# A change to a kernel

A Trainium2 kernel in Tile. Each change is traced through the code before it is run; then its result is given, and at the end why.

## The inputs

From the reference program:

~~~python
D_MODEL = 1024
BATCH = 1
SEQ = 512
DEPTH = 2
SSM_HEAD_DIM = 64
SSM_HEADS = D_MODEL // SSM_HEAD_DIM
SSM_WIDTH = SSM_HEADS * SSM_HEAD_DIM
SSM_GROUPS = 2
SSM_STATE = 128
SSM_CONV = 7
SSM_CHUNK = 128
ATTN_HEAD_DIM = 64
ATTN_HEADS = D_MODEL // ATTN_HEAD_DIM
ATTN_KV_HEADS = ATTN_HEADS // 4
ATTN_WIDTH = ATTN_HEADS * ATTN_HEAD_DIM
KV_WIDTH = ATTN_KV_HEADS * ATTN_HEAD_DIM
WINDOW = 128
ATTN_BLOCK = 128
KEY_SPAN = ATTN_BLOCK + 2 * WINDOW
REL_BUCKETS = 32
REL_MAX_DIST = 128
MIX_WIDTH = SSM_WIDTH + ATTN_WIDTH
D_FF = 256 * ((8 * D_MODEL // 3 + 255) // 256)
FFN_CONV = 3
NORM_EPS = 1e-6
BC_WIDTH = SSM_GROUPS * SSM_STATE
CONV_CH = SSM_WIDTH + 2 * BC_WIDTH
Z_END = SSM_WIDTH
XBC_END = Z_END + CONV_CH
DT_END = XBC_END + 2 * SSM_HEADS
Q_END = DT_END + ATTN_WIDTH
K_END = Q_END + KV_WIDTH
IN_COLS = K_END + KV_WIDTH
kernel_name = "hymba_ssd_swa_convffn_encoder"
_drawn_inputs = setup_inputs
def setup_inputs(seed: int = 0) -> dict:
    key = jax.random.key(seed)
    ks = jax.random.split(key, 20)
    f32 = jnp.float32
    def nrm(k, shape, scale):
        return jax.random.normal(k, shape, f32) * scale
    dt0 = jnp.exp(jax.random.uniform(ks[6], (DEPTH, 2, SSM_HEADS), f32,
                                     math.log(1e-3), math.log(1e-1)))
    return {
        "x": nrm(ks[0], (BATCH, SEQ, D_MODEL), 1.0),
        "rel_bias": nrm(ks[1], (REL_BUCKETS, ATTN_HEADS), 0.5),
        "norm1_w": 1.0 + nrm(ks[2], (DEPTH, D_MODEL), 0.05),
        "w_in": nrm(ks[3], (DEPTH, D_MODEL, IN_COLS), D_MODEL ** -0.5),
        "conv_w": nrm(ks[4], (DEPTH, SSM_CONV, CONV_CH), SSM_CONV ** -0.5),
        "conv_b": nrm(ks[5], (DEPTH, CONV_CH), 0.01),
        "dt_bias": dt0 + jnp.log(-jnp.expm1(-dt0)),
        "a_log": jnp.log(jax.random.uniform(ks[7], (DEPTH, 2, SSM_HEADS), f32, 1.0, 16.0)),
        "d_skip": 1.0 + nrm(ks[8], (DEPTH, SSM_HEADS), 0.1),
        "ssm_norm_w": 1.0 + nrm(ks[9], (DEPTH, SSM_WIDTH), 0.05),
        "attn_sink": nrm(ks[10], (DEPTH, ATTN_HEADS), 0.5),
        "w_out": nrm(ks[11], (DEPTH, MIX_WIDTH, D_MODEL), MIX_WIDTH ** -0.5),
        "norm2_w": 1.0 + nrm(ks[12], (DEPTH, D_MODEL), 0.05),
        "w_up": nrm(ks[13], (DEPTH, D_MODEL, 2 * D_FF), D_MODEL ** -0.5),
        "ffn_conv_w": nrm(ks[14], (DEPTH, FFN_CONV, D_FF), FFN_CONV ** -0.5),
        "ffn_conv_b": nrm(ks[15], (DEPTH, D_FF), 0.01),
        "w_down": nrm(ks[16], (DEPTH, D_FF, D_MODEL), D_FF ** -0.5),
        "final_norm_w": 1.0 + nrm(ks[17], (D_MODEL,), 0.05),
    }
def setup_inputs(seed=0):
    import zlib
    import numpy as np
    out = dict(_drawn_inputs(seed))
    spreads = {}
    factors = {'conv_b': 3.829, 'attn_sink': 8.0, 'ffn_conv_b': 8.0}
    for name, (base, spread) in spreads.items():
        noise = np.random.default_rng([zlib.crc32(name.encode()), seed]).standard_normal(out[name].shape)
        drawn = base * np.exp(spread * noise) if base else spread * noise
        out[name] = __import__('jax').numpy.asarray(drawn.astype(out[name].dtype))
    for name, factor in factors.items():
        out[name] = (out[name] * factor).astype(out[name].dtype)
    return out
~~~

## The kernel

This version passes the check below. Parts that the changes do not touch are left out, as marked.

~~~python
from contextlib import ExitStack
import concourse.bass as bass
import concourse.tile as tile
from concourse import mybir
from concourse._compat import with_exitstack
F32 = mybir.dt.float32
F32R = mybir.dt.float32r
AF = mybir.ActivationFunctionType
ALU = mybir.AluOpType
PSUM = bass.MemoryType.PSUM
DRAM = bass.MemoryType.DRAM
P = 128
L = 512
NT = L // P
D = 1024
KT = D // P
DEPTH = 2
GROUPS = 2
GH = 8
HD = 64
SSM_W = 1024
X0 = 1024
# ... lines 23 to 28 left out
NKV = 4
FF = 2816
FT = FF // P
SPAN = 384
NEG = -1.0e30
EPS = 1e-6
LAG = 2
TAIL = 3
WBUF = 3
RBUF = 3
RATE_A = 1.2
RATE_S = 1.4
# ... lines 41 to 64 left out
):
    nc = tc.nc
    mm, turn128 = nc.tensor.matmul, nc.tensor.transpose
    V, S, G = nc.vector, nc.scalar, nc.gpsimd
    def f(ap):
        return ap.bitcast(F32)
    def pool(name, **kw):
        return tc.tile_pool(name=name, **kw)
    cp = ctx.enter_context(pool("const", bufs=1))
    rawp = ctx.enter_context(pool("raw", bufs=RBUF))
    wp = ctx.enter_context(pool("wsplit", bufs=WBUF))
    tp = ctx.enter_context(pool("acts", bufs=9))
    xp = ctx.enter_context(pool("stream", bufs=4))
    smp = ctx.enter_context(pool("small", bufs=4))
# ... lines 79 to 82 left out
    def nm(s):
        uid[0] += 1
        return f"{s}_{uid[0]}"
    def dense_bank():
        return psd.tile([P, 512], F32, tag="d", name=nm("pd"))
    def small_bank():
        return pss.tile([P, 512], F32, tag="s", name=nm("psm"))
# ... lines 90 to 94 left out
    pos = {"raw": 0, "split": 0}
    def take(key):
        idx = order[key]
        with tc.high_priority():
            prep_split(idx + WBUF)
            prep_raw(idx + WBUF + RBUF - 1)
        return splits.pop(key)
    def kcols(w, kt0, nkt, c0, ncol):
        return w[kt0 * P : (kt0 + nkt) * P, c0 : c0 + ncol].rearrange("(k p) c -> p k c", p=P)
    def multi_unit(w, kt0, nkt, cols):
        tot = sum(c[1] for c in cols)
        pieces = []
        off = 0
        for c0, ncol in cols:
            pieces.append((kt0, nkt, c0, ncol, off, tot))
            off += ncol
        return pieces
    def prep_raw(n):
        while pos["raw"] < min(n, len(units)):
            key, (w, pieces) = units[pos["raw"]]
            raw = rawp.tile([P, 1024], F32, tag="raw", name=nm("raw"))
            for kt0, nkt, c0, ncol, off, pitch in pieces:
                dst = raw[:, : nkt * pitch].rearrange("p (k c) -> p k c", k=nkt)
                nc.sync.dma_start(dst[:, :, off : off + ncol], kcols(w, kt0, nkt, c0, ncol))
            raws[key] = raw
            pos["raw"] += 1
    def prep_split(n):
        while pos["split"] < min(n, len(units)):
            prep_raw(pos["split"] + 1)
            key, (w, pieces) = units[pos["split"]]
            used = pieces[0][1] * pieces[0][5]
            raw = raws.pop(key)
            hi = wp.tile([P, 1024], F32R, tag="whi", name=nm("whi"))
            lo = wp.tile([P, 1024], F32R, tag="wlo", name=nm("wlo"))
            if key in scaled:
                n = used // len(scaled[key])
                for k, col in enumerate(scaled[key]):
                    ks, wcol = slice(k * n, (k + 1) * n), nprm[:, col, key[0] : key[0] + 1]
                    S.activation(hi[:, ks], raw[:, ks], AF.Copy, scale=wcol)
                    V.scalar_tensor_tensor(lo[:, ks], raw[:, ks], wcol, f(hi[:, ks]), ALU.mult, ALU.subtract)
            else:
                S.copy(hi[:, :used], raw[:, :used])
                V.tensor_tensor(lo[:, :used], raw[:, :used], f(hi[:, :used]), ALU.subtract)
            splits[key] = (hi, lo)
            pos["split"] += 1
    def add_unit(key, w, kt0, nkt, cols):
        order[key] = len(units)
        units.append((key, (w, multi_unit(w, kt0, nkt, cols))))
    for i in range(DEPTH):
        wi, wo, wu, wd = w_in[i], w_out[i], w_up[i], w_down[i]
        for j, (k0, n) in enumerate(((0, 3), (3, 3), (6, 2))):
            add_unit((i, "vdt", j), wi, k0, n, [(V0, 256), (DT0, 32)])
        def pair(name, cols):
            for j in range(2):
                add_unit((i, name, j), wi, 4 * j, 4, cols)
        pair("k", [(K0, 256)])
        for nme in ("bc0", "q0", "xa0", "q1", "xb0", "q2", "bc1", "q3", "xa1", "xb1"):
            g = int(nme[-1])
            if nme[0] == "q":
                pair(nme, [(Q0 + 256 * g, 256)])
            elif nme[0] == "b":
                pair(nme, [(B0 + P * g, P), (C0 + P * g, P)])
            else:
                pair(nme, [(X0 + 512 * g + 256 * (nme[1] == "b"), 256)])
        for g in range(GROUPS):
            for half in range(2):
                pair(f"z{g}{half}", [(512 * g + 256 * half, 256)])
        for half in range(2):
            for j in range(6):
                kt0 = (8 + 2 * j) if j < 4 else 2 * (j - 4)
                add_unit((i, f"o{half}", j), wo, kt0, 2, [(512 * half, 512)])
                if j >= 4:
                    scaled[i, f"o{half}", j] = (kt0, kt0 + 1)
        for j in range(4):
            add_unit((i, "o2", j), wo, 4 + j, 1, [(0, 1024)])
            scaled[i, "o2", j] = (4 + j,)
        for p in range(FT // 2):
            for nme, c0 in (("g", 0), ("u", FF)):
                for j in range(2):
                    add_unit((i, f"{nme}{p}", j), wu, 4 * j, 4, [(c0 + 256 * p, 256)])
        for j in range(FT):
            add_unit((i, "dn", j), wd, j, 1, [(0, 1024)])
    def tri(name, op, base, cm, step, src):
        t = cp.tile([P, P], F32R, name=name)
        G.affine_select(out=t, in_=src, pattern=[[step, P]], compare_op=op, fill=0.0, base=base, channel_multiplier=cm)
        return t
    x_dram = dp.tile([L, D], F32, name="x_dram")
    def stream_tile():
        return xp.tile([P, D], F32, tag="x4", name=nm("x4"))
    def load_x(src):
        tiles = [stream_tile() for _ in range(NT)]
        for t in range(NT):
            nc.sync.dma_start(tiles[t], src[t * P : (t + 1) * P, :])
        return tiles
    def norm_weight(npool, src):
        wb = npool.tile([P, D], F32, tag="wb", name=nm("wb"), bufs=2)
        nc.sync.dma_start(wb, src.unsqueeze(0).broadcast_to([P, D]))
        return wb
    start = ExitStack()
    start.enter_context(tc.manual_schedule())
    first = ctx.enter_context(ExitStack())
    npool0 = first.enter_context(pool("norm1_0", bufs=1, reuse_waits="tile", side="right"))
    x_sb = [stream_tile() for _ in range(NT)]
    wrow = npool0.tile([1, D], F32, name="wrow")
    nc.scalar.dma_start(wrow, norm1_w[0:1])
    nc.sync.dma_start(x_sb[0], x_in[0:P])
    prep_raw(1)
    nc.sync.dma_start(x_sb[1], x_in[P : 2 * P])
    prep_raw(2)
    nc.sync.dma_start(x_sb[2], x_in[2 * P : 3 * P])
    prep_raw(3)
    nc.sync.dma_start(x_sb[3], x_in[3 * P : 4 * P])
    ones = cp.tile([P, P], F32, name="ones")
    G.memset(ones, 1.0)
    warm = cp.tile([P, 1], F32, name="warm")
    S.activation(warm, ones[:, 0:1], AF.Exp)
    ident = cp.tile([P, P], F32, name="ident")
    G.affine_select(out=ident, in_=ones, pattern=[[-1, P]], compare_op=ALU.is_equal, fill=0.0, base=0, channel_multiplier=1)
    mhalf = cp.tile([P, 1], F32, name="mhalf")
    G.memset(mhalf, -0.5)
    wb0 = npool0.tile([P, D], F32, name="wb0")
    for b in range(2):
# ... lines 217 to 219 left out
    def load_toep(g):
        src = table[4 * g : 4 * g + 4].unsqueeze(0).broadcast_to([P, 4, 512])
        nc.gpsimd.dma_start(toep[g].rearrange("h p c -> p h c"), src)
    def setup():
        for dst, row, n, r in ((cprm, crow, 12, DEPTH * 8), (fprm, frow, FT, DEPTH * 4), (nprm, nrow, KT, DEPTH)):
            ps = small_bank()
            pv = ps[:, : n * r].rearrange("p (a b) -> p a b", a=n)
            for j in range(n):
                turn128(pv[:, j, :], row[:, j * P : (j + 1) * P], ident[:r, :r])
            V.tensor_copy(dst, pv)
    def mm3(o, lh, ll, rh, rl, start, stop):
        mm(o, lh, rh, start=start, stop=False)
        mm(o, lh, rl, start=False, stop=False)
        mm(o, ll, rh, start=False, stop=stop)
    def act_tile(dt=F32R):
        return tp.tile([P, 4, L], dt, tag="t8", name=nm("t8"))
    def rstd_of(ss, n, width=1):
        ms = smp.tile([P, width], F32, tag=f"ms{width}", name=nm("ms"))
        G.tensor_scalar(ms, ss, 1.0 / n, EPS, ALU.mult, ALU.add)
        rs = smp.tile([P, width], F32, tag=f"rs{width}", name=nm("rs"))
        G.tensor_tensor(rs, ms, mhalf.broadcast_to([P, width]), ALU.pow)
        return rs
    def first_norm(t):
        xn = npool0.tile([P, D], F32, tag="xn", name=nm("xn"), bufs=2)
        ss = smp.tile([P, 1], F32, tag="ss1", name=nm("ss"))
        S.activation(xn, x_sb[t], AF.Square, scale=1.0 / 32.0, accum_out=ss)
        rs = smp.tile([P, 1], F32, tag="rs1", name=nm("rs"))
        G.tensor_scalar(rs, ss, EPS, None, ALU.add)
        G.tensor_tensor(rs, rs, mhalf, ALU.pow)
        yield
        for b in range(2):
            cs = slice(512 * b, 512 * b + 512)
            V.scalar_tensor_tensor(xn[:, cs], x_sb[t][:, cs], rs, wb0[:, cs], ALU.mult, ALU.mult)
        yield
        for b in range(2):
            turn_split(xn, t, b, hT)
        yield
    def turn_split(xn, t, b, dst):
        ps = small_bank()
        pv = ps.rearrange("p (k c) -> p k c", k=4)
        for j in range(4):
            kt = 4 * b + j
            turn128(pv[:, j, :], xn[:, kt * P : (kt + 1) * P], ident)
        h, l = dst[b]
        hs, ls = h[:, :, t * P : (t + 1) * P], l[:, :, t * P : (t + 1) * P]
        S.copy(hs, pv)
        V.tensor_tensor(ls, pv, f(hs), ALU.subtract)
    def norm_token(npool, t, wb, dst):
        xn = npool.tile([P, D], F32, tag="xn", name=nm("xn"), bufs=4)
        ss = smp.tile([P, 2], F32, tag="ss", name=nm("ss"))
        halves = [slice(512 * b, 512 * b + 512) for b in range(2)]
        for b, cs in enumerate(halves):
            sq = xn[:, cs]
            if dst is None and b == 0:
                G.tensor_tensor(sq, x_sb[t][:, cs], wb[:, cs], ALU.mult)
                sq = npool.tile([P, 512], F32, tag="sq", name=nm("sq"), bufs=2)
            S.activation(sq, x_sb[t][:, cs], AF.Square, scale=1.0 / 32.0, accum_out=ss[:, b : b + 1])
        rs = smp.tile([P, 1], F32, tag="rs1", name=nm("rs"))
        G.tensor_scalar(rs, ss[:, 0:1], ss[:, 1:2], EPS, ALU.add, ALU.add)
        G.tensor_tensor(rs, rs, mhalf, ALU.pow)
        for b, cs in enumerate(halves):
            if dst is None:
                if b == 0:
                    S.mul(xn[:, cs], xn[:, cs], rs)
                else:
                    V.scalar_tensor_tensor(xn[:, cs], x_sb[t][:, cs], rs, wb[:, cs], ALU.mult, ALU.mult)
                nc.sync.dma_start(out[t * P : (t + 1) * P, cs], xn[:, cs])
            elif b == 0:
                V.scalar_tensor_tensor(xn[:, cs], x_sb[t][:, cs], rs, wb[:, cs], ALU.mult, ALU.mult)
            else:
                S.mul(xn[:, cs], x_sb[t][:, cs], rs)
                G.tensor_tensor(xn[:, cs], xn[:, cs], wb[:, cs], ALU.mult)
        if dst is None:
            return
        for b in range(2):
            turn_split(xn, t, b, dst)
    def ws_part(key, j, acts, banks, w=None, sl=slice(0, L)):
        hi, lo = w or take(key + (j,))
        hv = hi.rearrange("p (k c) -> p k c", k=4)
        lv = lo.rearrange("p (k c) -> p k c", k=4)
        ah, al = acts[j]
        for c in range(2):
            cs = slice(c * P, (c + 1) * P)
            for k in range(4):
                mm3(
                    banks[c][:, sl],
                    hv[:, k, cs],
                    lv[:, k, cs],
                    ah[:, k, sl],
                    al[:, k, sl],
                    start=(j == 0 and k == 0),
                    stop=(j == 1 and k == 3),
                )
    def ws_pair(key, acts, parts=1):
        banks = [dense_bank() for _ in range(2)]
        if parts == 1:
            for j in range(2):
                ws_part(key, j, acts, banks)
        else:
            ws = [take(key + (j,)) for j in range(2)]
            n = L // parts
            for p in range(parts):
                for j in range(2):
                    ws_part(key, j, acts, banks, ws[j], slice(p * n, (p + 1) * n))
        return banks
    def bc_last(ap, n):
        return ap.unsqueeze(2).broadcast_to([P, ap.shape[1], n])
    def conv(dst, src, taps, bias, nt):
        half = nt // 2
        S.activation(dst, src, AF.Identity, bias=bias, scale=taps[half])
        for k in range(nt):
            d = k - half
            if d == 0:
                continue
            lo, hi = max(0, -d), min(L, L - d)
            V.scalar_tensor_tensor(dst[:, lo:hi], src[:, lo + d : hi + d], taps[k], dst[:, lo:hi], ALU.mult, ALU.add)
    class Side:
        def __init__(self):
            self.steps = []
            self.credit = 0.0
        def run(self, gen, rate):
            for _ in gen:
                self.credit = min(self.credit + rate, 2.0)
                while self.credit >= 1.0 and self.steps:
                    self.credit -= 1.0
                    self.steps.pop(0)()
        def finish(self):
            while self.steps:
                self.steps.pop(0)()
    hT = [(act_tile(), act_tile()) for _ in range(2)]
    t_le = tri("t_le", ALU.is_ge, 0, -1, 1, ones)
    t_ge = tri("t_ge", ALU.is_ge, 0, 1, -1, ones)
# ... lines 352 to 354 left out
    def bcast(name, src, width):
        t = cp.tile([P, width], F32, name=name)
        nc.scalar.dma_start(t, src.unsqueeze(0).broadcast_to([P, width]))
        return t
    dtb_all = bcast("dtb_all", dt_bias.rearrange("a b c -> (a b c)"), DEPTH * 32)
    alog_all = bcast("alog_all", a_log.rearrange("a b c -> (a b c)"), DEPTH * 32)
    skip_all = bcast("skip_all", d_skip.rearrange("a b -> (a b)"), DEPTH * 16)
    sink_all = bcast("sink_all", attn_sink.rearrange("a b -> (a b)"), DEPTH * 16)
    expa_all = cp.tile([P, DEPTH * 32], F32, name="expa_all")
    cprm = cp.tile([P, 12, DEPTH * 8], F32, name="cprm")
    fprm = cp.tile([P, FT, DEPTH * 4], F32, name="fprm")
    nprm = cp.tile([P, KT, DEPTH], F32, name="nprm")
    table = dp.tile([16, 512], F32, name="table")
    sums = [dp.tile([NT, 32, P], F32, name=f"sums{i}") for i in range(DEPTH)]
    toep = [dp.tile([4, P, 512], F32, name=f"toep{g}") for g in range(NKV)]
    setupx = ctx.enter_context(ExitStack())
    fp0 = setupx.enter_context(pool("setup", bufs=1, reuse_waits="tile", side="right"))
    rb = fp0.tile([32, 32], F32, name="rb")
    oh = fp0.tile([32, 512], F32, name="oh")
    tb = fp0.tile([32, 512], F32, name="tb")
# ... lines 375 to 378 left out
    crow = fp0.tile([DEPTH * 8, 1536], F32, name="crow")
    frow = fp0.tile([DEPTH * 4, FF], F32, name="frow")
    nrow = fp0.tile([DEPTH, SSM_W], F32, name="nrow")
# ... lines 382 to 387 left out
    def bias_table():
        ps_tb = small_bank()
        mm(ps_tb[:32, :], rb, oh, start=True, stop=True)
        V.tensor_copy(tb[:, 127:384], ps_tb[:32, 127:384])
        nc.gpsimd.dma_start(table, tb[:16, :])
        load_toep(0)
    for i in range(DEPTH):
        side = Side()
        with ExitStack() as mix:
            ep = mix.enter_context(pool(f"mixer_{i}", bufs=1, reuse_waits="tile"))
            def g_ws(key, acts, done):
                banks = [dense_bank() for _ in range(2)]
                for j in range(2):
                    ws_part(key, j, acts, banks)
                    if j == 1:
                        done(banks)
                    yield
            v_sb = ep.tile([P, NT, 256], F32, name=nm("v"))
            own = ep.tile([P, NT, 2, 16], F32, name=nm("own"))
            dts = ep.tile([P, NT, 32], F32, name=nm("dts"))
            ex = ep.tile([P, 6, NT, 16], F32, name=nm("ex"))
            sd = ep.tile([P, 2, NT, 16], F32, name=nm("sd"))
            run = ep.tile([P, NT, 2, 16], F32, name=nm("run"))
            xdt = ep.tile([P, NT, 32], F32, name=nm("xdt"))
            vb = [dense_bank() for _ in range(NT)]
            def vdt(t, j):
                k0, n = ((0, 3), (3, 3), (6, 2))[j]
                hv, lv = (w[:, : n * 288].rearrange("p (k c) -> p k c", k=n) for w in vw[j])
                sl = slice(t * P, (t + 1) * P)
                for k in range(n):
                    kt = k0 + k
                    ah, al = hT[kt // 4]
                    mm3(vb[t][:, :288], ah[:, kt % 4, sl], al[:, kt % 4, sl], hv[:, k], lv[:, k], kt == 0, kt == KT - 1)
                if j == 2:
                    S.copy(v_sb[:, t, :], vb[t][:, :256])
                    V.tensor_tensor(xdt[:, t, :], vb[t][:, 256:288], dtb_all[:, 32 * i : 32 * i + 32], ALU.add)
# ... lines 424 to 454 left out
            else:
                vw = [take((i, "vdt", j)) for j in range(3)]
                for t, j in ((t, j) for t in range(NT) for j in range(3)):
                    vdt(t, j)
            sp_e, sp_w, sp_w2, sp_a = (ep.tile([P, NT, 32], F32, name=nm("sp")) for _ in range(4))
# ... lines 460 to 480 left out
            def dt_sums():
                ps = small_bank()
                cum = ps[:, : 6 * 64].rearrange("p (n c h) -> p n c h", n=6, c=NT)
                for n, (m, o) in enumerate(
                    ((f(t_le), 0), (f(t_gt), 0), (f(t_ge), 16), (f(t_lt), 16), (ones, 0), (ones, 16))
                ):
                    mm(cum[:, n], m, sp_e[:, :, o : o + 16], start=True, stop=True)
                S.activation(ex, cum, AF.Exp)
                for d in range(2):
                    S.copy(run[:, :, d], cum[:, 2 * d])
                V.tensor_tensor(sd[:, 0], ex[:, 1], dts[:, :, 0:16], ALU.mult)
                V.tensor_tensor(sd[:, 1], ex[:, 3], dts[:, :, 16:32], ALU.mult)
            def dt_rows():
                psr = small_bank()
                for c in range(NT):
                    turn128(psr[:32, c * P : (c + 1) * P], run[:, c].rearrange("p d h -> p (d h)"), ident)
                runT = ep.tile([32, NT, P], F32, name=nm("runT"))
                V.tensor_copy(runT, psr[:32].rearrange("p (c l) -> p c l", c=NT))
                nc.gpsimd.dma_start(sums[i].rearrange("c r l -> r c l"), runT)
            def dt_own():
                V.tensor_scalar(sp_w, dts, 1e-37, None, ALU.max)
                S.activation(sp_a, sp_w, AF.Ln)
                S.activation(sp_w2, sp_a, AF.Exp, scale=-1.0)
                V.tensor_tensor(sp_w, sp_w, sp_w2, ALU.mult)
                V.scalar_tensor_tensor(sp_a, sp_w, -1.0, sp_a, ALU.add, ALU.add)
                V.tensor_tensor(
                    own.rearrange("p c d h -> p c (d h)"), sp_a, run.rearrange("p c d h -> p c (d h)"), ALU.subtract
                )
                V.tensor_tensor(own[:, :, 1], own[:, :, 1], own[:, :, 0], ALU.subtract)
# ... lines 510 to 518 left out
            def k_done(kb):
                for h in range(NKV):
                    r = (h % 2) * HD
                    src = kb[h // 2][r : r + HD, :]
                    for o in (0, HD):
                        S.copy(kst_h[o : o + HD, h], src)
                    for o in (0, HD):
                        V.tensor_tensor(kst_l[o : o + HD, h], src, f(kst_h[r : r + HD, h]), ALU.subtract)
            side.run(g_ws((i, "k"), hT, k_done), 0)
            class Item:
                pass
            def attn_scores(it):
# ... lines 531 to 536 left out
                m4 = smp.tile([P, 4], F32, tag="m4", name=nm("m4"))
                s4 = ap.tile([P, 4, SPAN + 2], F32, tag="s4", name=nm("s4"), bufs=3)
# ... lines 539 to 554 left out
                nm4 = smp.tile([P, 4], F32, tag="nm4", name=nm("nm4"))
                V.tensor_scalar(nm4, m4, -1.0, None, ALU.mult)
                den = smp.tile([P, 4], F32, tag="den", name=nm("den"))
# ... lines 558 to 561 left out
                rd = smp.tile([P, 4], F32, tag="rd", name=nm("rd"))
# ... lines 563 to 569 left out
            def attn_turn(it):
                it.pts = []
                for b in range(it.w // P):
                    ps = small_bank()
                    for h in range(4):
                        c = ((h % 2) * 2 + h // 2) * P
                        turn128(ps[:, c : c + P], it.s4[:, h, b * P : (b + 1) * P], ident)
                    pt = ap.tile([P, 512], F32, tag="pt", name=nm("pt"), bufs=4)
                    S.copy(pt, ps)
                    it.pts.append(pt)
# ... lines 580 to 593 left out
            def attn_push(it):
                line.append(it)
                k = len(line)
                if k >= LAG + 2 and line[k - LAG - 2]:
                    attn_values(line[k - LAG - 2])
                if k >= LAG + 1 and line[k - LAG - 1]:
                    attn_turn(line[k - LAG - 1])
                if it:
                    attn_scores(it)
            def g_q(g):
                def done(qb):
                    qst = []
                    for h in range(4):
                        q = ap.tile([P, L], F32R, tag="qst", name=nm("q"), bufs=8)
                        r = (h % 2) * HD
                        src = qb[h // 2][r : r + HD, :]
                        S.mul(q[r : r + HD], src, HD ** -0.5)
                        V.scalar_tensor_tensor(
                            q[HD - r : 2 * HD - r], src, HD ** -0.5, f(q[r : r + HD]), ALU.mult, ALU.subtract
                        )
                        qst.append(q)
                    mixA.append(stream_tile().rearrange("p (k c) -> p k c", k=2))
                    items = []
                    for n in range(NT):
                        it = Item()
                        it.g, it.n, it.qst, it.mix = g, n, qst, mixA[g]
                        items.append(it)
                    def first(items=items):
                        bias = []
                        for b in range(2):
                            bt = ap.tile([P, 2, SPAN], F32, tag="bias", name=nm("bias"), bufs=2)
                            src = bass.AP(
                                tensor=toep[g].tensor,
                                offset=toep[g].offset + 2 * b * P * 512 + 127,
                                ap=[[511, P], [P * 512, 2], [1, SPAN]],
                            )
                            nc.gpsimd.dma_start(bt, src)
                            bias.append(bt)
                        if i == 0 and g < NKV - 1:
                            load_toep(g + 1)
                        for it in items:
                            it.bias = bias
                    first()
                    for it in items:
                        side.steps.append(lambda it=it: attn_push(it))
                yield from g_ws((i, f"q{g}"), hT, done)
            turns = []
            def flush():
                while turns:
                    turns.pop(0)()
            def xbc(g, r):
                def stage(banks, cts, dsts):
                    for bank, ct, dst in zip(banks, cts, dsts):
                        prm = cprm[:, ct, 8 * i : 8 * i + 8]
                        conv(dst, bank, [prm[:, k : k + 1] for k in range(7)], prm[:, 7:8], 7)
                    for dst in dsts:
                        S.activation(dst, dst, AF.Silu)
                def bc_done(banks):
                    bT = ep.tile([P, L], F32, tag="xT", name=nm("bT"), bufs=2)
                    cT = ep.tile([P, L], F32, tag="cT", name=nm("cT"), bufs=2)
                    stage(banks, (8 + g, 10 + g), (bT, cT))
                    r.update(bT=bT, cT=cT)
                    turns.append(bc_turn)
                def bc_turn():
                    bT, cT = r["bT"], r["cT"]
                    ps = small_bank()
                    for c in range(NT):
                        turn128(ps[:, c * P : (c + 1) * P], bT[:, c * P : (c + 1) * P], ident)
                    bk = ep.tile([P, L], F32, tag="bk", name=nm("bk"), bufs=2)
                    S.copy(bk, ps)
                    cb = ep.tile([P, L], F32, tag="cb", name=nm("cb"), bufs=2)
                    ps = small_bank()
                    for c in range(NT):
                        sl = slice(c * P, (c + 1) * P)
                        mm(ps[:, sl], bT[:, sl], cT[:, sl], start=True, stop=True)
                    S.copy(cb, ps)
                    own_cb = smp.tile([P, NT], F32, tag="own_cb", name=nm("own_cb"))
                    for c in range(NT):
                        sl = slice(c * P, (c + 1) * P)
                        junk = ep.tile([P, P], F32, tag="junk", name=nm("junk"), bufs=1)
                        V.scalar_tensor_tensor(
                            junk, ps[:, sl], 1.0, ident, ALU.mult, ALU.mult, accum_out=own_cb[:, c : c + 1]
                        )
                    skf = ep.tile([P, NT, GH], F32, tag="skf", name=nm("skf"), bufs=2)
                    V.tensor_tensor(skf, dts[:, :, 16 + GH * g : 16 + GH * g + GH], bc_last(own_cb, GH), ALU.mult)
                    V.tensor_tensor(
                        skf,
                        skf,
                        skip_all[:, 16 * i + GH * g : 16 * i + GH * g + GH].unsqueeze(1).broadcast_to([P, NT, GH]),
                        ALU.add,
                    )
                    r.update(bk=bk, cb=cb, skf=skf)
                def x_done(b, banks):
                    flush()
                    if b == 0:
                        r["xk"] = act_tile(F32)
                    xk = r["xk"]
                    xTs = [ep.tile([P, L], F32, tag="xT", name=nm("xT"), bufs=2) for _ in range(2)]
                    stage(banks, (4 * g + 2 * b, 4 * g + 2 * b + 1), xTs)
                    for c2, xT in enumerate(xTs):
                        def turn(xT=xT, col=(2 * b + c2) * P):
                            ps = small_bank()
                            for c in range(NT):
                                turn128(ps[:, c * P : (c + 1) * P], xT[:, c * P : (c + 1) * P], ident)
                            S.copy(xk[:, :, col : col + P], ps.rearrange("p (c k) -> p c k", c=NT))
                        turns.append(turn)
                def bc_first(banks):
                    flush()
                    bc_done(banks)
                return [g_ws((i, f"bc{g}"), hT, bc_first)] + [
                    g_ws((i, f"{nme}{g}"), hT, lambda banks, b=b: x_done(b, banks)) for b, nme in enumerate(("xa", "xb"))
                ]
            def g_z(g, r):
                sz = act_tile(F32)
                r["sz"] = sz
                for half in range(2):
                    ws = [take((i, f"z{g}{half}", j)) for j in range(2)]
                    cs = slice(256 * half, 256 * half + 256)
                    for tp in range(2):
                        bank = dense_bank()
                        for t in (2 * tp, 2 * tp + 1):
                            o = bank[:, (t % 2) * 256 : (t % 2) * 256 + 256]
                            sl = slice(t * P, (t + 1) * P)
                            for kt in range(KT):
                                hv, lv = (w.rearrange("p (k c) -> p k c", k=4)[:, kt % 4] for w in ws[kt // 4])
                                ah, al = hT[kt // 4]
                                mm3(o, ah[:, kt % 4, sl], al[:, kt % 4, sl], hv, lv, kt == 0, kt == KT - 1)
                        flush()
                        S.activation(sz[:, 2 * tp : 2 * tp + 2, cs], bank.rearrange("p (t c) -> p t c", t=2), AF.Silu)
                        yield
            mixS = [None, None]
            def ssd_steps(sp, g, r):
                h0 = GH * g
                xk, bk, cT, cb, skf = (r[k] for k in ("xk", "bk", "cT", "cb", "skf"))
                def s2(tag, bufs):
                    return sp.tile([P, 512], F32, tag=tag, name=nm(tag), bufs=bufs)
                def v3(t):
                    return t.rearrange("p (h c) -> p h c", h=GH)
                def v4(t):
                    return t.rearrange("p (h c) -> p h c", h=4)
                prev = [{}, {}]
                def states(step):
                    for d in range(2):
                        c = step if d == 0 else NT - 1 - step
                        nxt = c + 1 if d == 0 else c - 1
                        xf = s2("xf", 2)
                        V.tensor_tensor(v3(xf), v3(xk[:, c]), bc_last(sd[:, d, c, h0 : h0 + GH], HD), ALU.mult)
                        st = s2("st", 6)
                        if step:
                            G.tensor_tensor(v3(st), v3(prev[d][c]), bc_last(ex[:, 4 + d, c, h0 : h0 + GH], HD), ALU.mult)
                        ps = small_bank()
                        mm(ps, bk[:, c * P : (c + 1) * P], xf, start=True, stop=True)
                        if step:
                            V.tensor_tensor(st, st, ps, ALU.add)
                        else:
                            S.copy(st, ps)
                        prev[d][nxt] = st
                rows, ems, pys = {}, {}, {}
                def fetch(u):
                    c, hq = u // 2, 2 * g + u % 2
                    rw = sp.tile([P, 2, 4, P], F32, tag="rows", name=nm("rows"), bufs=3)
                    src = bass.AP(
                        tensor=sums[i].tensor,
                        offset=sums[i].offset + (c * 32 + 4 * hq) * P,
                        ap=[[0, P], [16 * P, 2], [1, 4 * P]],
                    )
                    nc.gpsimd.dma_start(rw.rearrange("p d h l -> p d (h l)"), src)
                    rows[u] = rw
                def decay(u):
                    c, hh = u // 2, h0 + 4 * (u % 2)
                    rw = rows.pop(u)
                    for h in range(4):
                        S.activation(rw[:, 1, h], rw[:, 1, h], AF.Identity, bias=own[:, c, 1, hh + h : hh + h + 1])
                    V.copy_predicated(rw[:, 0], behind.unsqueeze(1).broadcast_to([P, 4, P]), rw[:, 1])
                    for h in range(4):
                        S.activation(rw[:, 0, h], rw[:, 0, h], AF.Exp, bias=own[:, c, 0, hh + h : hh + h + 1])
                    em = s2("em", 3)
                    V.tensor_tensor(
                        v4(em), rw[:, 0], cb[:, c * P : (c + 1) * P].unsqueeze(1).broadcast_to([P, 4, P]), ALU.mult
                    )
                    ems[u] = em
                def inner(u):
                    c, half = u // 2, u % 2
                    if half == 0:
                        pys[c] = small_bank()
                    for h in range(4):
                        hc = (4 * half + h) * HD
                        mm(
                            pys[c][:, hc : hc + HD],
                            ems[u][:, h * P : (h + 1) * P],
                            xk[:, c, hc : hc + HD],
                            start=True,
                            stop=True,
                        )
                def outer(c):
                    y = s2("y", 2)
                    G.tensor_tensor(v3(y), v3(xk[:, c]), bc_last(skf[:, c], HD), ALU.mult)
                    for d in range(2):
                        if c not in prev[d]:
                            continue
                        po = small_bank()
                        mm(po, cT[:, c * P : (c + 1) * P], prev[d][c], start=True, stop=True)
                        yo = s2("yo", 2)
                        V.tensor_tensor(v3(yo), v3(po), bc_last(ex[:, 2 * d, c, h0 : h0 + GH], HD), ALU.mult)
                        G.tensor_tensor(y, y, yo, ALU.add)
                    V.tensor_tensor(y, y, pys[c], ALU.add)
                    sz = r["sz"]
                    V.tensor_tensor(sz[:, c], sz[:, c], y, ALU.mult)
                    ss = smp.tile([P, 1], F32, tag="gss", name=nm("gss"))
                    S.activation(y, sz[:, c], AF.Square, accum_out=ss)
                    rss[c] = rstd_of(ss, 512)
                rss = {}
                def turn(c):
                    sz = r["sz"]
                    if mixS[g] is None:
                        mixS[g] = (act_tile(), act_tile())
                    V.tensor_scalar(sz[:, c], sz[:, c], rss[c], None, ALU.mult)
                    ps = small_bank()
                    pv = ps.rearrange("p (k c) -> p k c", k=4)
                    for j in range(4):
                        turn128(pv[:, j], sz[:, c, j * P : (j + 1) * P], ident)
                    h, l = (m[:, :, c * P : (c + 1) * P] for m in mixS[g])
                    S.copy(h, pv)
                    V.tensor_tensor(l, pv, f(h), ALU.subtract)
                def step(k):
                    if k + 1 in range(8):
                        fetch(k + 1)
                    if k - 1 in range(NT - 1):
                        states(k - 1)
                    if k - 2 in range(8):
                        inner(k - 2)
                    if k - 1 in range(8):
                        decay(k - 1)
                    c, odd = divmod(k - 2, 2)
                    if odd and c in range(NT):
                        outer(c)
                return [lambda k=k: step(k) for k in range(-1, 10)] + [lambda c=c: turn(c) for c in range(NT)]
            r0, r1 = {}, {}
            xs0, xs1 = xbc(0, r0), xbc(1, r1)
            dense = [xs0[0], g_q(0), xs0[1], g_q(1), xs0[2], g_q(2), xs1[0], g_q(3), xs1[1], xs1[2]]
            later = {1: dt_sums, 3: dt_rows, 5: dt_own}
            for n, gen in enumerate(dense):
                side.run(gen, RATE_A if n > 1 else 0)
                if n in later:
                    later[n]()
                if n == 7:
                    side.steps += [lambda: attn_push(None)] * (LAG + 1)
            flush()
            side.finish()
            apx.close()
            spx = ExitStack()
            sp = spx.enter_context(pool(f"ssd_{i}", bufs=1, reuse_waits="tile"))
            side.steps += ssd_steps(sp, 0, r0)
            side.run(g_z(0, r0), RATE_S)
            side.run(g_z(1, r1), RATE_S)
            mixT = []
            for b in range(2):
                h, l = act_tile(), act_tile()
                for k in range(4):
                    a = mixA[2 * b + k // 2][:, k % 2]
                    S.copy(h[:, k], a)
                    V.tensor_tensor(l[:, k], a, f(h[:, k]), ALU.subtract)
                mixT.append((h, l))
            side.steps += ssd_steps(sp, 1, r1)
            x_sb = load_x(x_in if i == 0 else x_dram)
            def g_out(half):
                banks = [dense_bank() for _ in range(NT)]
                for j in range(6):
                    hi, lo = take((i, f"o{half}", j))
                    hv = hi.rearrange("p (k c) -> p k c", k=2)
                    lv = lo.rearrange("p (k c) -> p k c", k=2)
                    for t in range(NT):
                        for k in range(2):
                            kt = 2 * j + k
                            ah, al = mixT[kt // 4] if kt < 8 else mixS[0]
                            sl = slice(t * P, (t + 1) * P)
                            mm3(banks[t], ah[:, kt % 4, sl], al[:, kt % 4, sl], hv[:, k], lv[:, k], kt == 0, kt == 11)
                    if j == 5:
                        for t in range(NT):
                            xs = x_sb[t][:, half * 512 : half * 512 + 512]
                            V.tensor_tensor(xs, xs, banks[t], ALU.add)
                    yield
            for half in range(2):
                side.run(g_out(half), RATE_S)
            side.finish()
            spx.close()
        def token_outer(key, nkt, acts, after):
            banks = [(dense_bank(), small_bank()) for _ in range(NT)]
            def part(t, kts, ws):
                sl = slice(t * P, (t + 1) * P)
                for half in range(2):
                    for kt, (hi, lo) in zip(kts, ws):
                        ah, al = acts(kt)
                        cs = slice(512 * half, 512 * half + 512)
                        mm3(banks[t][half], ah[:, sl], al[:, sl], hi[:, cs], lo[:, cs], kt == 0, kt == nkt - 1)
            for kt in range(nkt - TAIL):
                w = take(key + (kt,))
                for t in range(NT):
                    part(t, (kt,), (w,))
            kts = range(nkt - TAIL, nkt)
            last = [take(key + (kt,)) for kt in kts]
            for t in range(NT):
                part(t, kts, last)
                for half in range(2):
                    xs = x_sb[t][:, half * 512 : half * 512 + 512]
                    V.tensor_tensor(xs, xs, banks[t][half], ALU.add)
                if t:
                    after(t - 1)
            after(NT - 1)
        with ExitStack() as ffn:
            fp = ffn.enter_context(pool(f"ffn_{i}", bufs=1, reuse_waits="tile"))
            h2 = [(act_tile(), act_tile()) for _ in range(2)]
            wb = norm_weight(fp, norm2_w[i])
            token_outer(
                (i, "o2"),
                4,
                lambda kt: (mixS[1][0][:, kt], mixS[1][1][:, kt]),
                lambda t: norm_token(fp, t, wb, h2),
            )
            p_sb = []
            for ft in range(0, FT, 4):
# ... lines 915 to 917 left out
                else:
                    p_sb += [fp.tile([P, L], F32, name=nm("p")) for _ in range(FT - ft)]
            for p in range(FT // 2):
                gb = ws_pair((i, f"g{p}"), h2, 2 if p == 0 else 1)
                sg = []
                for c in range(2):
                    ft = 2 * p + c
                    prm = fprm[:, ft, 4 * i : 4 * i + 4]
                    s = fp.tile([P, L], F32, tag="sg", name=nm("sg"), bufs=4)
                    conv(s, gb[c], [prm[:, k : k + 1] for k in range(3)], prm[:, 3:4], 3)
                    S.activation(s, s, AF.Silu)
                    sg.append(s)
                ub = ws_pair((i, f"u{p}"), h2)
# ... lines 931 to 933 left out
            def p_split(kt):
                if kt not in cache:
                    h = fp.tile([P, L], F32R, tag="ph", name=nm("ph"), bufs=3)
                    l = fp.tile([P, L], F32R, tag="pl", name=nm("pl"), bufs=3)
                    S.copy(h, p_sb[kt])
                    V.tensor_tensor(l, p_sb[kt], f(h), ALU.subtract)
                    cache[kt] = (h, l)
                return cache[kt]
            lastw = i == DEPTH - 1
            wb = norm_weight(fp, final_norm_w if lastw else norm1_w[i + 1])
            hT = None if lastw else [(act_tile(), act_tile()) for _ in range(2)]
            def after(t):
                norm_token(fp, t, wb, hT)
                if not lastw:
                    nc.sync.dma_start(x_dram[t * P : (t + 1) * P, :], x_sb[t])
            token_outer((i, "dn"), FT, p_split, after)
_INS = [
# ... lines 951 to 953 left out
def _onehot():
    import numpy as np
    starts = (12, 16, 23, 32, 46, 64, 91)
    oh = np.zeros((32, 512), np.float32)
    for m in range(127, 384):
        rel = m - 255
        n = abs(rel)
        b = n if n < 8 else 8 + sum(n >= s for s in starts)
        oh[b + (16 if rel > 0 else 0), m] = 1.0
    return oh
def kernel(**inputs):
    import numpy as _np
# ... lines 966 to 974 left out
    for name, a in given.items():
        arrays[f"in_{name}_dram"] = a
        args.append(nc.dram_tensor(f"in_{name}_dram", a.shape, _mybir.dt.from_np(a.dtype), kind="ExternalInput").ap())
    args.append(nc.dram_tensor("out_0_dram", (L, D), F32, kind="ExternalOutput").ap())
    with _tile.TileContext(nc) as tc:
        encoder_kernel(tc, *args)
    r = _run(nc, [arrays], core_ids=[0])
    return r.results[0]["out_0_dram"].reshape(1, L, D)
~~~

## The check

Each version is built for the chip and then run in the instruction-level simulator with its race detector on. The run must end, and the outputs must be finite and agree with the reference within bounds. A version can fail by a data race, a semaphore race, a deadlock, NaN or inf, wrong values, a read of memory that it has not written, or a refusal by the build. The simulator fills memory that was never written with NaN and refuses most reads of bytes that still belong to an earlier tile. Tile gives a tile its slot at its first write; tiles of one tag take their slots in the order in which the code first writes them, while other ready work may be reordered; a deadlock over slots is found when the kernel is built.

## Change 1, to the kernel above

~~~diff
--- before.py
+++ after.py
@@ -157,8 +157,8 @@
             else:
                 pair(nme, [(X0 + 512 * g + 256 * (nme[1] == "b"), 256)])
         for g in range(GROUPS):
-            for half in range(2):
-                pair(f"z{g}{half}", [(512 * g + 256 * half, 256)])
+            for j in range(4):
+                add_unit((i, f"z{g}", j), wi, 2 * j, 2, [(512 * g, 512)])
         for half in range(2):
             for j in range(6):
                 kt0 = (8 + 2 * j) if j < 4 else 2 * (j - 4)
@@ -706,21 +706,21 @@
             def g_z(g, r):
                 sz = act_tile(F32)
                 r["sz"] = sz
-                for half in range(2):
-                    ws = [take((i, f"z{g}{half}", j)) for j in range(2)]
-                    cs = slice(256 * half, 256 * half + 256)
-                    for tp in range(2):
-                        bank = dense_bank()
-                        for t in (2 * tp, 2 * tp + 1):
-                            o = bank[:, (t % 2) * 256 : (t % 2) * 256 + 256]
-                            sl = slice(t * P, (t + 1) * P)
-                            for kt in range(KT):
-                                hv, lv = (w.rearrange("p (k c) -> p k c", k=4)[:, kt % 4] for w in ws[kt // 4])
-                                ah, al = hT[kt // 4]
-                                mm3(o, ah[:, kt % 4, sl], al[:, kt % 4, sl], hv, lv, kt == 0, kt == KT - 1)
-                        flush()
-                        S.activation(sz[:, 2 * tp : 2 * tp + 2, cs], bank.rearrange("p (t c) -> p t c", t=2), AF.Silu)
-                        yield
+                banks = [dense_bank() for _ in range(NT)]
+                for j in range(4):
+                    hi, lo = take((i, f"z{g}", j))
+                    hv = hi.rearrange("p (k c) -> p k c", k=2)
+                    lv = lo.rearrange("p (k c) -> p k c", k=2)
+                    for t in range(NT):
+                        sl = slice(t * P, (t + 1) * P)
+                        for k in range(2):
+                            kt = 2 * j + k
+                            ah, al = hT[kt // 4]
+                            mm3(banks[t], ah[:, kt % 4, sl], al[:, kt % 4, sl], hv[:, k], lv[:, k], kt == 0, kt == KT - 1)
+                        if j == 3:
+                            S.activation(sz[:, t], banks[t], AF.Silu)
+                    flush()
+                    yield
             mixS = [None, None]
             def ssd_steps(sp, g, r):
                 h0 = GH * g
@@ -827,7 +827,7 @@
                     c, odd = divmod(k - 2, 2)
                     if odd and c in range(NT):
                         outer(c)
-                return [lambda k=k: step(k) for k in range(-1, 10)] + [lambda c=c: turn(c) for c in range(NT)]
+                return [lambda k=k: step(k) for k in range(-1, 10)], [lambda c=c: turn(c) for c in range(NT)]
             r0, r1 = {}, {}
             xs0, xs1 = xbc(0, r0), xbc(1, r1)
             dense = [xs0[0], g_q(0), xs0[1], g_q(1), xs0[2], g_q(2), xs1[0], g_q(3), xs1[1], xs1[2]]
@@ -843,7 +843,8 @@
             apx.close()
             spx = ExitStack()
             sp = spx.enter_context(pool(f"ssd_{i}", bufs=1, reuse_waits="tile"))
-            side.steps += ssd_steps(sp, 0, r0)
+            steps0, turns0 = ssd_steps(sp, 0, r0)
+            side.steps += steps0
             side.run(g_z(0, r0), RATE_S)
             side.run(g_z(1, r1), RATE_S)
             mixT = []
@@ -854,7 +855,8 @@
                     S.copy(h[:, k], a)
                     V.tensor_tensor(l[:, k], a, f(h[:, k]), ALU.subtract)
                 mixT.append((h, l))
-            side.steps += ssd_steps(sp, 1, r1)
+            steps1, turns1 = ssd_steps(sp, 1, r1)
+            side.steps += steps1[:1] + turns0 + steps1[1:] + turns1
             x_sb = load_x(x_in if i == 0 else x_dram)
             def g_out(half):
                 banks = [dense_bank() for _ in range(NT)]
~~~

### Trace

1. Hunks.
- Units: `z{g}{half}` (4 names, 2 units of 4 k-tiles × 256 columns each) becomes `z{g}` with 4 units of 2 k-tiles × 512 columns. This touches tags `raw`, `whi`, `wlo`.
- `g_z`: four dense banks (tag `d`) are held through four `take` calls. `sz[:, t]` is written only at j == 3, and there are four yields.
- `ssd_steps` returns two lists: 11 steps and 4 turns.
- First call: only `steps0` is queued before `g_z(0)`.
- Second call: the queue becomes `steps1[:1] + turns0 + steps1[1:] + turns1`, moving one group 1 step ahead of the group 0 turns.

2. Unit shapes and order. `add_unit((i, f"z{g}", j), wi, 2 * j, 2, [(512 * g, 512)])` gives tot = 512, so the raw view is 2·512 = 1024 columns, the full tile. Rows run 256j to 256j+255: j = 0 covers k-tiles 0, 1 and j = 3 covers 6, 7. Columns are 0..511 or 512..1023, exactly the z range (Z_END = 1024). `used` is 2·512 = 1024. The keys are not in `scaled`, so the plain copy/subtract branch runs. Registration z0 0..3, z1 0..3, then `o0` equals the take order. The count stays at 8 per layer, so later indices do not shift.

3. Does the weight ring hold? `take` at idx prepares up to idx+2, three slots for WBUF = 3. Unit idx+2 reuses the slot of idx−1, whose matmuls were all emitted before this take, because each j finishes its t loop first. The old code held two units at once, so demand on the ring falls.

4. Matmul operands. `hi.rearrange("p (k c) -> p k c", k=2)` gives [128, 2, 512]; `hv[:, k]` is 512 moving columns and `ah[:, kt % 4, sl]` is 128 stationary columns. The output `banks[t]` is [128, 512] fp32 = 2048 bytes, one bank.
 First trip: j=0, k=0, kt=0, start. Middle: j=2, k=1, kt=5, `hT[1]`, tile 1. Last: kt=7, stop. Within one bank only one group is open, so `start` clears only that group's bits; the old two-groups-per-bank layout is gone. The Trainium skill says a first matmul clears bits over its whole 2 KiB bank in the written quadrants, and here that is its own bank alone.

5. Are four dense banks available at once? The pool line is left out, but `g_out` and `token_outer` already keep four open. In `g_z(1)`, `banks[t]` takes the slot freed by the Silu of `g_z(0)`, emitted earlier. Side steps and `flush` use only `small_bank`, so no side step needs a dense bank held by `g_z`.

6. Silu operands: `S.activation(sz[:, t], banks[t], AF.Silu)`, [128, 512] to [128, 512], PSUM to SBUF fp32, after the stop matmul of bank t. Its semaphores come from Tile.

7. Is `sz` written before `outer` reads it? Formerly it was filled by halves; now nothing is written until the fourth segment. `outer(0)` is in step k=3 (divmod(1, 2) = (0, 1)), the fifth in the list. The credit on entry decides, so it has to be formed.
 Attention runs with rate 1.2. n=2 leaves 0.4; n=3 leaves 0.8, with four items queued. At n=4 the fifth addition falls just below 2 in double precision (1.2 is stored slightly low): one pop and 0.9999…, then the cap 2.0, two pops, 0. n=5: 0.2, 0.4. n=6: 0.6, 0.8. n=7: one pop, 0.9999…, queue empty; q3 appends four; cap 2.0, two pops, 0. The three None pushes are appended. n=8: 0.2, 0.4. n=9: 0.6, 0.8. `finish` does not alter credit, so entry is 0.8. Exact arithmetic instead of doubles also reaches 0.8.

8. `g_z` at rate 1.4. g_z(0): yield 1: cap 2.0, pops k=−1, 0, credit 0. Yield 2: pops k=1, 0.4. Yield 3: pops k=2, 0.8. The fourth segment then emits all four Silus. Yield 4: cap 2.0, pops k=3, 4. So `outer(0)` is emitted after every slice of `sz` has a writer. Any entry credit allows at most four pops in three yields, so the order does not rest on 0.8.

9. g_z(1): yield 5 pops k=5 (0.4), 6 pops k=6 (0.8), 7 pops k=7, 8 (0), 8 pops k=9 (0.4). Total 11: `steps0` is empty and `rss[0..3]` exist.

10. Are the turns of group 0 done before `g_out(0)` reads `mixS[0]`? `mixT[kt // 4] if kt < 8 else mixS[0]` reads it from j=4 on, after four yields. If None or partly written there, the build would raise or data would be unwritten. The queue now puts one extra step, `step(-1)`, ahead. From 0.4: yield 1: 1.8, pops `step(-1)`, 0.8. Yield 2: cap 2.0, pops turn(0), turn(1). Yield 3: pops turn(2), 0.4. Yield 4: pops turn(3). Five pops cover one step and four turns exactly, with no margin. All `mixS[0]` columns are written before j=4.

11. Does layer 0 or the omitted text change that credit? `side` is created per layer and the k run has rate 0. The deciding omitted lines for the first projection (partly left out) could touch it only if they run `side` with a nonzero rate; this is not guessed at. Layer 1 takes the visible `else`, with no `side` call.

12. Moved `step(-1)` of group 1. k+1 = 0, so it only does `fetch(0)`: k−1 = −2, k−2 = −3, and divmod(−3, 2) = (−2, 1), where c is not in range(4). It takes a `rows` slot (3); group 0's last decay, u=7 at k=8, was emitted. It reads `sums[i]`, written by `dt_rows` much earlier.

13. `rs1` has four slots. Group 0's `outer(0..3)` fill them and turn(0..3) release them. Group 1's first `outer` is at its k=3, behind `turns0`. No allocation comes between, so no slot cycle.

14. `t8`, nine slots. During `g_z`: hT 4, xk0, xk1, sz0, sz1 = 8. `mixT` takes 4 while hT is freed by the last `g_z(1)` matmul and xk0 by step k=9. Live: xk1, sz0, sz1, mixT 4 = 7; `mixS[0]` makes 9. turn(3) frees sz0; after group 1's `outer(3)` xk1 is free too, leaving sz1, mixT 4, mixS[0] 2 = 7, so `mixS[1]` makes 9. The first-write order is sz0, sz1, mixT, mixS[0], mixS[1]. This closes by the count.

15. `mixS[1]` is first read in `token_outer`, after `side.finish()`; `turns1` sit at the queue's end and are popped by then.

16. Weighing. Operands, banks and slots close. The riskiest access is the j=4 read of `mixS[0]`, closed by the fourth yield popping turn(3), exactly in time; the `sz` read by `outer(0)` is likewise closed by yield 4. What remains is the omitted lines possibly altering credit. A pass is forecast.

Verdict before the run: it passes the check (chance of passing: 88 in 100).

### Result

The version passed the check. It also gave the right result on a Trainium2 chip.

## Why change 1 passed

A near version read memory that it had not written, or went out of bounds:

~~~text
RuntimeError: Attempt to read data for sbuf tensor t8_589_3012 (id: 416) accessed memory that's potentially conflicting with
  - t8_13_124 (line 235, id: 22)
~~~

From that version to this one:

~~~diff
--- before.py
+++ after.py
@@ -857,7 +857,5 @@
                 mixT.append((h, l))
             steps1, turns1 = ssd_steps(sp, 1, r1)
-            for n in range(NT):
-                side.steps += [steps1[n], turns0[n]]
-            side.steps += steps1[NT:] + turns1
+            side.steps += steps1[:1] + turns0 + steps1[1:] + turns1
             x_sb = load_x(x_in if i == 0 else x_dram)
             def g_out(half):
~~~

The most fragile place is `g_out(0)` at j = 4, where `mixT[kt // 4] if kt < 8 else mixS[0]` first reads `mixS[0]`. Those columns come only from turn(0) to turn(3) of group 0, popped by `Side.run` as credit allows.

Eight `g_z` yields at 1.4 pop 11 steps and leave 0.4. The first four yields of `g_out(0)` then pop 1, 2, 1 and 1. `steps1[:1] + turns0 + steps1[1:] + turns1` makes those five pops `step(-1)` and all four turns, so every token column is written before the read, with none to spare.

The near version queued `[steps1[n], turns0[n]]` alternately. Its five pops were steps1[0], turns0[0], steps1[1], turns0[1], steps1[2]. Turns 2 and 3 were still queued, so columns 256 to 511 of `mixS[0]` had no writer when the t = 2 matmul came.

The message fits: a `t8` tile is read while its bytes conflict with an earlier one, `t8_13_124`. The read tile is likely half of `mixS[0]`, the earlier one likely a layer 0 `hT` tile; the message does not name them so. The near version on a chip: not run.

The deciding rule is the code's emission order, with the checker's refusal of another tile's bytes. The starting kernel was protected by queueing the turns directly behind group 0's steps, ahead of group 1's.

The trace in hindsight. The forecast was right. Step 10 decided it: five pops cover `step(-1)` and four turns before j = 4, and the near version's failure confirms how tight that is. Step 8 closed the other moved order, four pops at most before the Silus are emitted. 

Step 11 rested on left-out lines that might alter the entry credit. The code settles that: at 1.4 with the 2.0 cap, the twelve yields up to j = 4 pop 16 items from any entry credit, exactly 11 steps plus five. Step 5 inferred the dense pool's size from `g_out` and `token_outer`; the pass bears it out.

To carry over. When queued producers are drained by a credit rate beside a consumer loop, count the pops up to the consumer's first read and check that every producer lies within that count; reordering the queue alone can leave tile columns unwritten.
